# A change to a kernel

A Trainium2 kernel in raw Bass. Each change is traced through the code before it is run; then its result is given, and at the end why.

## The inputs

From the reference program:

~~~python
D_MODEL = 1024
BATCH = 1
SEQ = 256
DEPTH = 4
CHUNK = 64
N_MIXERS = 3
N_LAYERS_A = (DEPTH + 2) // 3
N_LAYERS_B = (DEPTH + 1) // 3
N_LAYERS_C = DEPTH // 3
RMS_EPS = 1e-6
N_MOD = 6
D_FF = -(-8 * D_MODEL // (3 * 256)) * 256
M_D_INNER = 2 * D_MODEL
M_HEAD_DIM = 64
M_HEADS = M_D_INNER // M_HEAD_DIM
M_GROUPS = 8
M_D_STATE = 128
M_D_CONV = 4
M_CONV_DIM = M_D_INNER + 2 * M_GROUPS * M_D_STATE
M_D_IN_PROJ = M_D_INNER + M_CONV_DIM + M_HEADS
R_HEAD_DIM = 64
R_HEADS = D_MODEL // R_HEAD_DIM
R_DECAY_LORA = max(32, int(round(1.8 * D_MODEL ** 0.5 / 32)) * 32)
R_AAA_LORA = max(32, int(round(1.8 * D_MODEL ** 0.5 / 32)) * 32)
R_GATE_LORA = max(32, int(round(0.6 * D_MODEL ** 0.8 / 32)) * 32)
R_GN_EPS = 64e-5
F_HEAD_DIM = 64
F_HEADS = D_MODEL // F_HEAD_DIM
Q_BLOCK = 128
kernel_name = 'hybrid_ssd_rwkv7_fox_adaln_trunk'
~~~

The reference program's inputs, by name, type and shape:

~~~text
x: float32 [1, 256, 1024]
c: float32 [1, 1024]
ada_w: float32 [4, 1024, 6144]
ada_b: float32 [4, 6144]
norm1_w: float32 [4, 1024]
norm2_w: float32 [4, 1024]
ffn_w1: float32 [4, 1024, 2816]
ffn_w3: float32 [4, 1024, 2816]
ffn_w2: float32 [4, 2816, 1024]
m_in_w: float32 [2, 1024, 6176]
m_conv_w: float32 [2, 4, 4096]
m_conv_b: float32 [2, 4096]
m_dt_bias: float32 [2, 32]
m_A_log: float32 [2, 32]
m_D: float32 [2, 32]
m_norm_w: float32 [2, 2048]
m_out_w: float32 [2, 2048, 1024]
r_mix: float32 [1, 6, 1024]
r_w_rkv: float32 [1, 3, 1024, 1024]
r_w0: float32 [1, 1024]
r_w1: float32 [1, 1024, 64]
r_w2: float32 [1, 64, 1024]
r_a0: float32 [1, 1024]
r_a1: float32 [1, 1024, 64]
r_a2: float32 [1, 64, 1024]
r_g1: float32 [1, 1024, 160]
r_g2: float32 [1, 160, 1024]
r_k_k: float32 [1, 1024]
r_k_a: float32 [1, 1024]
r_r_k: float32 [1, 16, 64]
r_lnx_w: float32 [1, 1024]
r_lnx_b: float32 [1, 1024]
r_out_w: float32 [1, 1024, 1024]
f_qkvf_w: float32 [1, 1024, 3088]
f_fgate_b: float32 [1, 16]
f_q_norm_w: float32 [1, 64]
f_k_norm_w: float32 [1, 64]
f_out_w: float32 [1, 1024, 1024]
~~~

## The kernel

This version passes the check below. Parts that the changes do not touch are left out, as marked.

~~~python
from contextlib import ExitStack
import math
import numpy as np
import concourse.bass as bass
from concourse import mybir
ALU = mybir.AluOpType
ACT = mybir.ActivationFunctionType
AX = mybir.AxisListType
F32 = mybir.dt.float32
F32R = mybir.dt.float32r
P = 128
D = 1024
S = 256
DEPTH = 4
KD = D // P
TT = S // P
NB = 512
# ... lines 18 to 24 left out
HD = 64
# ... lines 26 to 28 left out
CH = 64
NC = S // CH
# ... lines 31 to 69 left out
def trunk(nc, t, out):
    with ExitStack() as ctx:
        def sb(name, shape):
            return ctx.enter_context(nc.sbuf_tensor(name, shape, F32))
        def sem(name):
            return ctx.enter_context(nc.semaphore(name))
        base = -(-nc.sbuf_base // 32) * 32
        ARENA = 25600
        arena = sb("arena", [P, ARENA])
        hT = sb("hT", [P, KD, S])
# ... lines 80 to 93 left out
        after = sb("after", [P, P])
# ... lines 95 to 105 left out
        epsc = sb("epsc", [P, 3])
# ... lines 107 to 110 left out
        pend = sb("pend", [P, KD, NC])
# ... lines 112 to 119 left out
        h_lo = part("h_lo", ARENA, KD, S)
# ... lines 121 to 126 left out
        ry_hi = part("ry_hi", 18432, KD, S)
        ry_lo = part("ry_lo", 20480, KD, S)
# ... lines 129 to 131 left out
        def carve(off, *dims):
            n = int(np.prod(dims))
            assert off + n <= ARENA, (off, n)
            v = arena[:, off:off + n]
            if len(dims) == 2:
                v = v.rearrange("p (a b) -> p a b", a=dims[0])
            elif len(dims) == 3:
                v = v.rearrange("p (a b c) -> p a b c", a=dims[0], b=dims[1])
            elif len(dims) == 4:
                v = v.rearrange("p (a b c d) -> p a b c d", a=dims[0], b=dims[1], c=dims[2])
            return v
        vrow = carve(8192, NVT, P)
        nsq = carve(0, KD, S)
        x_rows = carve(2048, TT, D)
        gx = carve(13312, 3, NB)
        ada = carve(ARENA - 6144, 6, D)
        xbcT = carve(0, 32, S)
        xd = carve(8192, TT, M_IN)
        sqz = carve(8192, M_KT, S)
        scT = carve(12288, M_G, 384)
        dec = carve(15360, 3, 384)
        gm = carve(16512, 4, 384)
        m_pieces = part("m_pieces", 18048, TT, 96)
        m_rows = part("m_rows", 18112, 384)
        m_narrow = carve(8192, S)[0:M_H, :]
        f_narrow = carve(10240, S)[0:M_H, :]
        zs = carve(15360, 2, NB)
        rsm = carve(16512, 2, S)
        dtv = carve(18560, 5, TT, M_H)
        fqk = carve(0, 2, KD, S)
        fv = carve(4096, TT, D)
        fsq = carve(8192, 2, NB)
        frs = carve(9216, 2, NB)
        flg = carve(10240, 6, 384)
        fpT = carve(12544, 4, 384)
        fst = carve(14080, 4, 2, R_H)
        ffv = carve(14208, 5, TT, R_H)
        f_pieces = part("f_pieces", 16640, TT, 96)
        f_rows = part("f_rows", 16832, 384)
        A8 = [carve(2048 * i, KD, S) for i in range(8)]
        r_dx, r_xsA, r_xsB, r_s, r_a, r_r, r_k, r_v = A8
        def unsplit(name, off, *shape):
            return nc.alloc_sbuf_tensor_at(name, [P, *shape], F32, offset=w_base + 4 * off)
        NE = 2 * R_H
        r_before, r_P = (unsplit(nm, 2048 * i, NE, CH) for i, nm in enumerate(("r_before", "r_P")))
        r_upto = carve(2048, NE, CH)
        r_KU = unsplit("r_KU", 4096, NE, 2, CH)
# ... lines 179 to 185 stand in the diff
        r_F1 = carve(7680, KD, HD)
        r_hid = carve(18432, 3, S)
        r_vt = hT[:, :, :].rearrange("p a b -> p (a b)").rearrange("p (t d) -> p t d", t=TT)
        r_bt = arena[:, 0:2048].rearrange("p (t d) -> p t d", t=TT)
        r_kt = arena[:, 4096:6144].rearrange("p (t d) -> p t d", t=TT)
        r_xsR, r_xsG = r_v, carve(21504, KD, S)
# ... lines 192 to 197 stand in the diff
        aux_full, aux_free = sem("aux_bank_full"), sem("aux_bank_free")
        woven_full, woven_read = sem("woven_gates_full"), sem("woven_gates_read")
        acc_full, acc_free = sem("acc_full"), sem("acc_free")
        act_step, dve_step, pool_step = sem("act_step"), sem("dve_step"), sem("pool_step")
        landed = [sem(f"slot_landed{i}") for i in range(RING)]
        ada_used, unit_used = sem("ada_slot_used"), sem("unit_used")
        hi_ready, split_ready = sem("unit_hi_ready"), sem("unit_split_ready")
        h_hi_ready, h_split, g_hi_ready, g_split = sem("h_hi_ready"), sem("h_split"), sem("g_hi_ready"), sem("g_split")
        ident_ready = sem("identity_ready")
        wn_split = sem("narrow_weight_split")
        vcol_ready = sem("vectors_ready")
        consts, vec_landed, x_landed, row_landed = sem("consts"), sem("vectors_landed"), sem("x_landed"), sem("rows_landed")
        first_tap = sem("conv_first_tap")
        masks_ready, nbias_landed = sem("masks_ready"), sem("narrow_bias_landed")
        selectors_ready, pieces_ready = sem("selectors_ready"), sem("sum_pieces_ready")
        c_landed, qkw_landed, d_landed, dskip_ready = sem("c_landed"), sem("qk_norm_landed"), sem("d_skip_landed"), sem("d_skip_ready")
        cond_ready, seventh_ready = sem("cond_ready"), sem("seventh_tile_updated")
        mod_ready = [sem(f"mod_ready{i}") for i in range(2)]
        pair_added = sem("square_pair_added")
        nsq_ready, rstd_ready, t_ready, h_ready = sem("norm_squares_ready"), sem("rstd_ready"), sem("scaled_ready"), sem("h_ready")
        rows_act, rows_dve = sem("rows_from_act"), sem("rows_from_dve")
        wdt_landed = sem("narrow_weight_landed")
        dt_e, decay_ready = sem("dt_e"), sem("decay_rates_ready")
        xbc_silu, a_ready, gmat_ready = sem("xbc_silu"), sem("log_decay_ready"), sem("gmat_ready")
        z_ready, yz_ready, sq_ready, rs_ready, yn_ready = (sem("z_ready"), sem("yz_ready"), sem("sq_ready"),
                                                          sem("rs_ready"), sem("yn_ready"))
        yn_done = sem("yn_done")
        f_sq, f_rs, f_qk = sem("fox_sq"), sem("fox_rs"), sem("fox_qk_ready")
        f_max, f_exp, f_norm = sem("fox_max"), sem("fox_exp"), sem("fox_norm")
        xs_ready, xk_ready, k_scaled = sem("rwkv_xs_ready"), sem("rwkv_key_input_ready"), sem("rwkv_key_scaled")
        r_v2a, r_a2v = sem("rwkv_dve_to_act"), sem("rwkv_act_to_dve")
# ... lines 229 to 234 stand in the diff
        def add(key, *parts):
            key_of[key] = len(loads)
            loads.append(parts)
        def slot(n):
            return ring[:, n % RING, :]
        def rows(w, n0, nn):
            return w[:, n0:n0 + nn].rearrange("(k p) n -> p k n", p=P)
        unit_of, n_units = {}, [0]
        def split(key, *parts):
            add(key, *parts)
            unit_of[key_of[key]] = n_units[0]
            n_units[0] += 2
        def load_ada(l, i):
            m, k = divmod(i, 4)
            add(("ada", l, i), (slice(0, SLOT), t["ada_w"][l][256 * k:256 * k + 256, m * D:(m + 1) * D].rearrange(
                "(k p) n -> p k n", p=P), P, D))
        def load_cols(how, key, w, n0):
            how(key, (slice(0, SLOT), rows(w, n0, 256), P, 256))
        def load_down(how, key, w, i):
            how((*key, i), (slice(0, SLOT), w[256 * i:256 * i + 256, :].rearrange("(k p) n -> p k n", p=P), P, D))
# ... lines 255 to 271 left out
        for l in range(DEPTH):
# ... lines 273 to 284 left out
            elif l % 3 == 1:
                for i in range(2):
                    load_cols(add, ("rkv", 1, i), t["r_w_rkv"][0, 1], i * 256)
                add(("g1",), (slice(0, 1280), rows(t["r_g1"][0], 0, LORA_G), P, LORA_G))
                add(("lora",), (slice(0, 512), rows(t["r_w1"][0], 0, LORA), P, LORA),
                    (slice(512, 1024), rows(t["r_a1"][0], 0, LORA), P, LORA),
                    (slice(1024, 2048), t["r_w2"][0], (0, 64), 0),
                    (slice(1024, 2048), t["r_a2"][0], (64, 128), 0))
                for j, i in [(1, 2), (1, 3)] + [(j, i) for j in (0, 2) for i in range(4)]:
                    load_cols(add, ("rkv", j, i), t["r_w_rkv"][0, j], i * 256)
                add(("g2",), (slice(0, 1024), t["r_g2"][0, 0:128], (0, 128), 0),
                    (slice(1024, 2048), t["r_g2"][0, 128:160], (0, 32), 0))
                for i in range(4):
                    load_down(split, ("rout",), t["r_out_w"][0], i)
# ... lines 299 to 316 left out
        rout0 = first_unit("rout", 0)
# ... lines 318 to 331 left out
        def _(pe):
            jobs = {"act": 0, "dve": 0, "aux": 0}
            def open_bank(who):
                n = jobs[who]
                if n >= 2:
                    pe.wait_ge(act_free if who == "act" else dve_free, n - 1)
                return (psum_act if who == "act" else psum_dve)[n % 2]
            def close_bank(who, last):
                jobs[who] += 1
                last.then_inc(act_full if who == "act" else dve_full, 1)
                return jobs[who]
            def open_two(who):
                n = jobs[who]
                if who == "aux":
                    if n >= 3:
                        pe.wait_ge(aux_free, n - 2)
# ... lines 348 to 358 left out
            def open_aux():
                n = jobs["aux"]
                if n >= 4:
                    pe.wait_ge(aux_free, n - 3)
                return psum_acc[n % 4]
            def close_aux(last):
                jobs["aux"] += 1
                last.then_inc(aux_full, 1)
                return jobs["aux"]
# ... lines 368 to 371 left out
            def all_read_out():
                if jobs["act"]:
                    pe.wait_ge(act_free, jobs["act"])
                if jobs["dve"]:
                    pe.wait_ge(dve_free, jobs["dve"])
# ... lines 377 to 384 left out
            def keep_busy(n):
                for _ in range(n):
                    mm(psum_acc[0][:, 0:S], ident[:, :], upto[:, 0:S])
# ... lines 388 to 405 left out
            def down(key, nk, rhs, between, ready=None):
# ... lines 407 to 455 left out
            def first_tiles(who, narrow=False, more=None):
                bn = None
                if narrow and who == "act":
                    if jobs["act"]:
                        pe.wait_ge(act_free, jobs["act"])
# ... lines 461 to 480 left out
                for k in range(KD):
                    low = h_parts(k)[1]
# ... lines 483 to 553 left out
            def norm(l, which):
                bank = []
                def pair(j):
                    if not bank:
                        bank.append(open_bank("act"))
                    added = count["down"] and j < 2
                    if added:
                        pe.wait_ge(pair_added, 2 * (count["down"] - 1) + j + 1)
                    for k in (2 * j,) if added else (2 * j, 2 * j + 1):
                        if not added:
                            pe.wait_ge(nsq_ready, 5 * norms[0] + (j + 1 if j < 3 else k - 2))
                        last = mm(bank[0][:, 0:S], ones[:, :], nsq[:, k, :], k == 0, k == KD - 1)
                    if j < 3:
                        return
                    close_bank("act", last)
                    if l and which == 0:
                        reduce_part(l, 2)
                    if count["down"]:
                        keep_busy(5 if which else 8 if l == 1 else 2)
                    norms[0] += 1
                    count["which"] = which
                    if (l, which) == (1, 0):
                        all_read_out()
                    else:
                        count["split norms"] = count.get("split norms", 0) + 1
                return pair
# ... lines 580 to 600 left out
            def mamba(o):
# ... lines 602 to 608 left out
                if count["down"]:
                    pe.wait_ge(acc_free, 4 * count["down"])
# ... lines 611 to 668 left out
                def square_sums(g):
                    pe.wait_ge(sq_ready, M_G * o + g + 1)
                    b = open_bank("act")
                    mm(b[:, 0:256], ones[:, :], sqz[:, 2 * g, :], True, False)
                    close_bank("act", mm(b[:, 0:256], ones[:, :], sqz[:, 2 * g + 1, :], False, True))
# ... lines 674 to 689 left out
            def fox():
                pe.wait_ge(wn_split, 2)
                note("fox")
                def head_sums(j):
                    pe.wait_ge(f_sq, j + 1)
                    b = open_bank("dve")
                    close_bank("dve", mm(b[:, :], halves[:, :], fsq[:, j % 2, :]))
# ... lines 697 to 732 left out
                pe.wait_ge(acc_free, 4 * count["down"])
                pe.wait_ge(aux_free, jobs["aux"])
# ... lines 735 to 777 left out
            def rwkv():
# ... lines 779 to 877 left out
                def both(pair, lh):
                    n = jobs["aux"]
                    pe.wait_ge(aux_free, n)
# ... lines 881 to 893 left out
                pe.wait_ge(acc_free, 4 * count["down"])
                grown, N_read, P_read, X_read = {}, {}, {}, {}
                def product(lv, pair):
# ... lines 897 to 899 left out
                    else:
                        pe.wait_ge(aux_free, grown[pair])
# ... lines 902 to 977 left out
                for pair in range(2):
                    pe.wait_ge(aux_free, grown[pair])
# ... lines 980 to 988 left out
                mark["solved"] = jobs["dve"]
                solved = jobs["act"]
# ... lines 991 to 993 left out
                read_out("dve", jobs["dve"])
                def chunk_round(banks, chunks, *terms):
                    last = [None, None]
                    for k in range(KD):
                        for n, (lh, rh) in enumerate(terms):
                            for s, c in enumerate(chunks):
                                tt, pr = c // 2, half(c % 2)
                                for q in range(2):
                                    h = 2 * k + q
                                    last[s] = mm(banks[s][half(q), k * HD:(k + 1) * HD], lh(pr, h, tt), rh(pr, h, tt),
                                                 n == 0, n == len(terms) - 1)
                    return last
                def by_head(v):
                    return lambda pr, h, tt: v[pr, tt, h * HD:(h + 1) * HD]
# ... lines 1008 to 1011 left out
                first = jobs["aux"] + 1
                close_two("aux", *chunk_round(open_two("aux"), (0, 1), *states))
                turned = close_two("dve", *chunk_round(open_two("dve"), (2, 1), (G, by_head(r_bt))))
                close_aux(chunk_round((open_aux(),), (2,), *states)[0])
                close_two("dve", *chunk_round(open_two("dve"), (2, 1), (G, by_entry(r_Arb))))
                def carry(c):
                    b = open_aux()
                    for q in range(2):
                        for k in range(KD):
                            last = mm(b[half(q), k * HD:(k + 1) * HD], r_T[c][half(q), k, :], r_St[c][half(q), k, :])
                    return close_aux(last)
                inner = (H, by_entry(r_Arb)), (by_head(r_vt), by_entry(r_upto))
                pe.wait_ge(aux_free, first)
# ... lines 1025 to 1027 left out
                pe.wait_ge(aux_free, second)
                third = carry(2)
                close_two("act", *chunk_round(open_two("act"), (2, 3), *inner))
                b = open_bank("dve")
                close_bank("dve", chunk_round((b,), (3,), (G, by_entry(r_Arb)))[0])
                shifted = jobs["dve"]
                def outer(banks, chunks):
                    last = [None, None]
                    for turn in range(2):
                        for k in range(KD):
                            for s, c in enumerate(chunks):
                                qr = half(turn ^ s)
                                last[s] = mm(banks[s][qr, k * HD:(k + 1) * HD], r_St[c][qr, k, :], Rd[qr, k, tokens(c)])
                    return last
                read_out("dve", shifted - 1)
# ... lines 1043 to 1062 stand in the diff
            close_bank("act", tr(b[:, 0:KD], vrow[0:KD, 0, :], KD))
            pe.wait_ge(masks_ready, 1)
            keep_busy(26)
            pe.wait_ge(vec_landed, 16 * n_vec_dmas)
            for v in range(NVT):
                r = min(P, NVEC - v * P)
                b = open_bank("act")
                close_bank("act", tr(b[:, 0:r], vrow[0:r, v, :], r))
            pe.wait_ge(consts, 1)
            pe.wait_ge(x_landed, 16)
            for j in range(4):
                b = open_bank("act")
# ... lines 1075 to 1077 left out
                close_bank("act", last)
            reduce_part(0, 0)
            first_norm = norm(0, 0)
            for j in range(4):
                first_norm(j)
            keep_busy(3)
            reduce_part(0, 1)
            keep_busy(4)
# ... lines 1086 to 1094 left out
        def _(dve):
# ... lines 1096 to 1098 left out
            def tell(ins, s=dve_step, hold=True):
                counts[s.name] = counts.get(s.name, 0) + 1
                ins.then_inc(s, 1)
                if hold:
                    dve.wait_ge(s, counts[s.name])
            def take():
                dve.wait_ge(dve_full, job[0] + 1)
                return psum_dve[job[0] % 2]
            def give(ins):
                job[0] += 1
                ins.then_inc(dve_free, 1)
                dve.wait_ge(dve_free, job[0])
            aux = [0]
            def take_aux():
                dve.wait_ge(aux_full, aux[0] + 1)
                return psum_acc[aux[0] % 4]
            def give_aux(ins):
                aux[0] += 1
                ins.then_inc(aux_free, 1)
                dve.wait_ge(aux_free, aux[0])
            def flat(v):
                return v.rearrange("p a b -> p (a b)")
            def col(name, i, n=1):
                return vcol[:, COL[name] + i:COL[name] + i + n]
            def wide(name, i, n=KD):
                return col(name, i, n).unsqueeze(2).broadcast_to([P, n, S])
            def adaln(l, i):
# ... lines 1126 to 1128 left out
                for k in range(2):
                    for hf in range(2):
# ... lines 1131 to 1133 left out
                        raw, scale = slot(n)[:, k * D + hf * NB:k * D + (hf + 1) * NB], col("c", 2 * k4 + k)
                        if k4 == 0 and k == 0:
                            ins = V.tensor_scalar(o, raw, scale, None, ALU.mult)
                        else:
                            ins = V.scalar_tensor_tensor(out=o, in0=raw, scalar=scale, in1=o, op0=ALU.mult, op1=ALU.add)
# ... lines 1139 to 1147 left out
            def stream(until):
                if not rwkv_done[0]:
                    until = min(until, before_rwkv)
                while at["load"] < len(loads):
                    n = at["load"]
                    if n in unit_of:
                        while at["unit"] < unit_of[n] + 2:
                            u = at["unit"]
                            if u >= until:
                                return
                            dve.wait_ge(hi_ready, u + 1)
                            raw = unit_view(n, u - unit_of[n])
                            o = w_lo[:, u % UNITS, :]
                            hi = w_hi[:, u % UNITS, :].bitcast(F32)
                            if len(raw.shape) == 3:
                                o, hi = (v.rearrange("p (k c) -> p k c", k=KD) for v in (o, hi))
                            tell(V.tensor_tensor(o, raw, hi, ALU.subtract), split_ready, hold=False)
                            at["unit"] += 1
                        release[n] = (split_ready, unit_of[n] + 2)
                    elif keys[n][0] == "ada":
                        if u_next(n) >= until:
                            return
                        adaln(*keys[n][1:])
                    at["load"] += 1
# ... lines 1172 to 1182 left out
            def reduced_part(l, m, turned=True):
                def pairs(v):
                    return v.rearrange("p (j h) -> p j h", h=2)
                bias = pairs(col("ada_b", 48 * l + 8 * m, KD))
# ... lines 1187 to 1192 left out
                which, scale = divmod(m, 3)
# ... lines 1194 to 1214 left out
            def norm(l, which):
                n = KD * norms[0]
                norms[0] += 1
                dve.wait_ge(rstd_ready, norms[0])
                splits = (l, which) != (1, 0)
                def low(k):
                    dve.wait_ge(h_hi_ready, KD * split_norms[0] + k + 1)
                    tell(V.scalar_tensor_tensor(out=h_lo[:, k, :], in0=hT[:, k, :], scalar=mcol[:, 16 * which + k:16 * which + k + 1],
                                                in1=h_hi2[which][:, k, :].bitcast(F32), op0=ALU.add, op1=ALU.subtract), h_split, hold=False)
                for k in range(KD):
                    tell(V.scalar_tensor_tensor(out=hT[:, k, :], in0=x[:, k, :], scalar=nsc[:, which, k:k + 1], in1=rstd[:, :],
                                                op0=ALU.mult, op1=ALU.mult), t_ready, hold=False)
                if splits:
                    for k in range(KD):
                        low(k)
                    split_norms[0] += 1
# ... lines 1231 to 1249 left out
            def ffn(l):
                f0 = first_unit("up", l, 0, 0)
                def low(i):
                    v = slice(2 * i, 2 * i + 2)
                    dve.wait_ge(g_hi_ready, KF // 2 * l + i + 1)
                    tell(V.tensor_tensor(flat(g_lo[:, v, :]), gx[:, i % 3, :], flat(g_hi[:, v, :]).bitcast(F32), ALU.subtract), g_split, hold=False)
# ... lines 1256 to 1271 left out
            def mamba(o):
# ... lines 1273 to 1278 left out
                for j in range(16):
# ... lines 1280 to 1282 left out
                    for tap in range(1, 4):
                        sft = 3 - (3 - tap)
                        for u in range(2):
                            c = 2 * j + u
                            w = col("m_conv_w", o * 128 + (3 - tap) * 32 + c)
                            ins = V.scalar_tensor_tensor(out=xbcT[:, c, sft:S], in0=b[:, u * S:(u + 1) * S - sft], scalar=w,
# ... lines 1289 to 1300 left out
                for j in range(8):
                    b = take()
                    for tt in range(TT):
                        ins = V.tensor_tensor(xd[:, tt, 256 * j:256 * j + 256].rearrange("p (h d) -> p h d", h=4),
# ... lines 1305 to 1329 left out
                def gated(g):
                    stream(f0 + 32 + 2 * g + UNITS)
                    if g < WOVEN:
                        dve.wait_ge(woven_read, WOVEN * o + g + 1)
                    else:
                        dve.wait_ge(act_free, mark[("zdone", o, g)][0])
                    tell(V.tensor_tensor(flat(xbcT[:, 2 * g:2 * g + 2, :]), flat(xbcT[:, 2 * g:2 * g + 2, :]), zs[:, g % 2, :], ALU.mult), yz_ready)
# ... lines 1337 to 1409 left out
            def rwkv():
# ... lines 1411 to 1450 left out
                for j in range(4):
                    b = take()
                    give(V.tensor_scalar(flat(r_xsB[:, 2 * j:2 * j + 2, :]), b[:, :], 1e-24, None, ALU.max))
                for j in range(4):
                    dve.wait_ge(r_a2v, 3 + j)
                    v = flat(r_xsA[:, 2 * j:2 * j + 2, :])
                    tell(V.tensor_tensor(v, v, flat(r_xsB[:, 2 * j:2 * j + 2, :]), ALU.mult))
                tell(V.scalar_tensor_tensor(out=flat(r_s), in0=flat(r_xsA), scalar=-1.0, in1=flat(r_s), op0=ALU.mult, op1=ALU.mult))
                tell(V.tensor_tensor(flat(r_xsA), flat(r_xsA), flat(r_a), ALU.mult))
                tell(V.tensor_tensor(flat(r_xsA), flat(r_xsA), flat(r_E), ALU.mult), r_v2p)
                dve.wait_ge(r_a2v, 7)
                tell(V.tensor_copy(pend[:, :, :], r_dx[:, :, CH - 1:S:CH]))
                def query(j, s=dve_step):
                    dve.wait_ge(act_free, mark["rproj"][0] + (j + 1 if j < 3 else 6))
                    v = slice(2 * j, 2 * j + 2)
                    tell(V.tensor_tensor(flat(r_r[:, v, :]), flat(r_raw[:, v, :]), flat(r_dx[:, v, :]), ALU.mult), s)
                query(0)
                query(1, r_v2p)
                tell(V.scalar_tensor_tensor(out=r_xsB[:, :, :], in0=r_a[:, :, :], scalar=-1.0, in1=wide("r_k_a", 0), op0=ALU.add, op1=ALU.mult))
                tell(V.scalar_tensor_tensor(out=flat(r_k), in0=flat(r_xsB), scalar=1.0, in1=flat(r_k), op0=ALU.add, op1=ALU.mult))
                query(2)
                def bonus(j):
                    b = take_aux()
                    v = flat(r_v[:, 2 * j:2 * j + 2, :])
                    give_aux(V.tensor_tensor(v, v, b[:, :], ALU.mult))
                def unit(v, u):
                    return v[:, 8 * u:8 * u + 8, :]
                def blocks(b, n=8):
                    return b[:, :].rearrange("p (e d) -> p e d", e=n)
                def every(m, n=8):
                    return m.unsqueeze(1).broadcast_to([P, n, CH])
                def both(pair, near, near_mask, far):
                    for i in range(2):
                        for q in range(2):
                            b = take_aux()[:, :].rearrange("p (e a d) -> p e a d", e=4, a=2)
                            E = slice(8 * (2 * pair + q) + 4 * i, 8 * (2 * pair + q) + 4 * i + 4)
                            tell(V.tensor_tensor(near[:, E, :], b[:, :, 0, :], every(near_mask, 4), ALU.mult))
                            give_aux(V.tensor_tensor(far[:, E, :], b[:, :, 1, :], every(upto_c[:, :], 4), ALU.mult))
                def first_inverses(pair):
                    both(pair, r_Z, level[:, 0, :], r_Arb)
                    for u in (2 * pair, 2 * pair + 1):
                        tell(V.tensor_tensor(unit(r_Z, u), unit(r_Z, u), every(eye_c[:, :]), ALU.add), inverse_ready)
                def product(lv, pair):
                    for h in range(2):
                        b = take()
                        give(V.tensor_tensor(unit(r_P, 2 * pair + h), blocks(b), every(level[:, lv, :]), ALU.mult))
                def grow(pair):
                    for odd in range(2):
                        b = take_aux()
                        v = r_Z[:, 16 * pair + odd:16 * pair + 16:2, :]
                        give_aux(V.tensor_tensor(v, v, blocks(b), ALU.add))
                def between_pairs(lv):
                    if lv == 2:
                        tell(V.tensor_tensor(flat(r_a), flat(r_raw), flat(r_k), ALU.mult))
                        tell(V.tensor_tensor(flat(r_k), flat(r_k), flat(r_E), ALU.mult))
# ... lines 1506 to 1508 left out
                def gated_bonus(j):
                    dve.wait_ge(act_free, mark["gate", j])
                    for k in (2 * j, 2 * j + 1):
                        tell(V.scalar_tensor_tensor(out=r_v[:, k, :], in0=r_v[:, k, :], scalar=col("r_lnx_b", k), in1=r_gate[:, k, :],
                                                    op0=ALU.add, op1=ALU.mult))
# ... lines 1514 to 1525 left out
                def ending(c):
                    return pend[:, :, c:c + 1].broadcast_to([P, KD, HD])
                for pair in range(2):
                    for u in (2 * pair, 2 * pair + 1):
                        b = take()
                        give(V.tensor_copy(r_GH[:, 8 * u + 4:8 * u + 8, :, :], b[:, :].rearrange("p (e a d) -> p e a d", e=4, a=2)))
                gated_bonus(0)
                for c, dst in ((0, r_St[1]), (1, r_F1)):
                    b = take_aux()
                    give_aux(V.tensor_tensor(dst[:, :, :], blocks(b), ending(c), ALU.mult))
# ... lines 1536 to 1541 stand in the diff
                    b = take()
                    cs = slice(c * CH, (c + 1) * CH)
                    give(V.tensor_tensor(r_r[:, :, cs], r_r[:, :, cs], blocks(b), ALU.add))
                shifted(2)
                shifted(1)
                rwkv_done[0] = True
                for c, rest in ((1, r_F1), (2, r_F2)):
                    stream(rout0 + c)
                    b = take_aux()
                    tell(V.tensor_tensor(r_St[c + 1][:, :, :], blocks(b), ending(c), ALU.mult))
# ... lines 1552 to 1581 stand in the diff
            for rounded, exact in ((ident_r, ident[:, :]), (neg_r, neg[:, 0:P]), (sel_r, sel[:, :])):
                tell(V.tensor_copy(rounded[:, :], exact), selectors_ready)
            dve.wait_ge(cond_ready, 1)
            for i in range(8):
                next_part()
                if i == 3:
                    split_narrow(1, M_H)
                if i == 6:
# ... lines 1590 to 1594 left out
            for l in range(DEPTH):
                norm(l, 0)
# ... lines 1597 to 1605 left out
                norm(l, 1)
# ... lines 1607 to 1612 left out
        def _(act):
# ... lines 1614 to 1616 left out
            def tell(ins, s=act_step, hold=True):
                counts[s.name] = counts.get(s.name, 0) + 1
                ins.then_inc(s, 1)
                if hold:
                    act.wait_ge(s, counts[s.name])
            def take():
                act.wait_ge(act_full, job[0] + 1)
                return psum_act[job[0] % 2]
            def give(ins):
                job[0] += 1
                ins.then_inc(act_free, 1)
                act.wait_ge(act_free, job[0])
            def flat(v):
                return v.rearrange("p a b -> p (a b)")
            def col(name, i):
                return vcol[:, COL[name] + i:COL[name] + i + 1]
# ... lines 1633 to 1635 left out
            def stream(until):
                if not rwkv_done[0]:
                    until = min(until, before_rwkv)
                while at[0] < min(until, n_units[0]):
                    u = at[0]
                    n = split_loads[u // 2]
                    if u % 2 == 0:
                        act.wait_ge(landed[n % RING], arrive_at[n])
                    if u >= UNITS:
                        act.wait_ge(*unit_release[u - UNITS])
                    o = w_hi[:, u % UNITS, :]
                    raw = unit_view(n, u % 2)
                    if len(raw.shape) == 3:
                        o = o.rearrange("p (k c) -> p k c", k=KD)
                    tell(A(o, raw, ACT.Copy), hi_ready)
                    at[0] += 1
# ... lines 1652 to 1654 left out
            def norm(l, which):
                for j in range(3):
                    if norms[0]:
                        act.wait_ge(acc_free, 4 * norms[0] - 3 + j)
                    tell(A(flat(nsq[:, 2 * j:2 * j + 2, :]), flat(x[:, 2 * j:2 * j + 2, :]), ACT.Square), nsq_ready, hold=False)
                if norms[0]:
                    act.wait_ge(seventh_ready, norms[0])
                tell(A(nsq[:, 6, :], x[:, 6, :], ACT.Square), nsq_ready, hold=False)
                if norms[0]:
                    act.wait_ge(acc_free, 4 * norms[0])
                tell(A(nsq[:, 7, :], x[:, 7, :], ACT.Square), nsq_ready, hold=False)
                b = take()
                give(A(rstd[:, :], b[:, 0:S], ACT.Ln, scale=1.0 / D, bias=epsc[:, 0:1]))
                tell(A(rstd[:, :], rstd[:, :], ACT.Exp, scale=-0.5), rstd_ready)
                if (l, which) == (0, 0):
                    stream(2)
                act.wait_ge(mod_ready[which], l + 1)
                for k in range(KD):
                    act.wait_ge(t_ready, KD * norms[0] + k + 1)
                    shift = mcol[:, 16 * which + k:16 * which + k + 1]
                    if (l, which) == (1, 0):
                        tell(A(hT[:, k, :], hT[:, k, :], ACT.Identity, bias=shift), h_ready, hold=False)
                    else:
                        tell(A(h_hi2[which][:, k, :], hT[:, k, :], ACT.Identity, bias=shift), h_hi_ready, hold=False)
                norms[0] += 1
            def ffn(l):
                f0 = first_unit("up", l, 0, 0)
                def high(i):
                    act.wait_ge(dve_free, mark[("ffn", l)][1] + i + 1)
                    tell(A(flat(g_hi[:, 2 * i:2 * i + 2, :]), gx[:, i % 3, :], ACT.Copy), g_hi_ready)
# ... lines 1685 to 1708 left out
            def mamba(o):
# ... lines 1710 to 1723 left out
                def first_taps(j):
                    act.wait_ge(dve_full, bank_of(j) + 1)
                    b = psum_dve[bank_of(j) % 2]
                    for u in range(2):
                        c = 2 * j + u
                        tell(A(xbcT[:, c, :], b[:, u * S:(u + 1) * S], ACT.Identity, scale=col("m_conv_w", o * 128 + 96 + c),
                               bias=col("m_conv_b", o * 32 + c)), first_tap)
# ... lines 1731 to 1761 left out
                def gated(g):
                    stream(f0 + 32 + 2 * g + UNITS)
                    if g == 0:
                        act.wait_ge(gmat_ready, M_H * (o + 1))
                    if g >= 2:
                        act.wait_ge(yz_ready, M_G * o + g - 1)
                    if g < WOVEN:
                        act.wait_ge(woven_full, WOVEN * o + g + 1)
                        tell(A(zs[:, g % 2, :], psum_acc[g][:, :], ACT.Silu), woven_read)
                    else:
                        b = take()
                        give(A(zs[:, g % 2, :], b[:, :], ACT.Silu))
# ... lines 1774 to 1847 left out
            def rwkv():
# ... lines 1849 to 1856 left out
                for j in range(4):
                    for dst, w in ((r_s, "r_w0"), (r_a, "r_a0")):
                        b = take()
                        for u in range(2):
                            k = 2 * j + u
                            ins = A(dst[:, k, :], b[:, u * S:(u + 1) * S], ACT.Sigmoid, bias=col(w, k))
                            give(ins) if u else tell(ins)
                def features(dst, j):
                    b = take()
                    give(A(flat(dst[:, 2 * j:2 * j + 2, :]), b[:, :], ACT.Copy))
# ... lines 1867 to 1872 left out
                tell(A(flat(r_s), flat(r_s), ACT.Exp, scale=-E_HALF), r_a2v)
                for j in range(4):
# ... lines 1875 to 1877 left out
                    tell(A(flat(r_xsB[:, 2 * j:2 * j + 2, :]), flat(r_xsA[:, 2 * j:2 * j + 2, :]), ACT.Square), r_a2p)
                tell(A(flat(r_E), flat(r_dx), ACT.Exp, scale=E_HALF), r_a2v)
                features(r_raw, 0)
                for j in range(4):
                    act.wait_ge(dve_free, mark["ksum"][1] + j + 1)
                    v = flat(r_xsB[:, 2 * j:2 * j + 2, :])
                    tell(A(v, v, ACT.Ln))
                    tell(A(v, v, ACT.Exp, scale=-0.5), r_a2v)
                tell(A(flat(r_dx), flat(r_dx), ACT.Exp, scale=-E_HALF), r_a2v)
                features(r_raw, 1)
                features(r_raw, 2)
                def blocks(b):
                    return b[:, :].rearrange("p (e d) -> p e d", e=8)
                def powers(pair):
                    for u in (2 * pair, 2 * pair + 1):
                        b = take()
                        give(A(r_N[:, 8 * u:8 * u + 8, :], blocks(b), ACT.Copy))
                def inverse_turned(pair):
                    for u in (2 * pair, 2 * pair + 1):
                        b = take()
                        give(A(r_X[:, 8 * u:8 * u + 8, :], blocks(b), ACT.Copy))
                def before_values(pair):
                    for u in (2 * pair, 2 * pair + 1):
                        b = take()
                        give(A(r_KU[:, 8 * u:8 * u + 8, 1, :], blocks(b), ACT.Copy))
# ... lines 1903 to 1910 left out
                def gate_out(j):
                    b = take()
                    give(A(flat(r_gate[:, 2 * j:2 * j + 2, :]), b[:, :], ACT.Copy))
                powers(0)
                features(r_raw, 3)
                features(r_v, 0)
                powers(1)
                for lv in range(1, 6):
                    inverse_turned(0)
                    if lv == 1:
                        features(r_v, 1)
                    elif lv == 2:
                        features(r_v, 3)
# ... lines 1924 to 1929 left out
                    if lv == 1:
                        features(r_v, 2)
# ... lines 1932 to 1936 left out
                        tokens(r_kt)
                        before_values(0)
                        before_values(1)
                        gate_out(2)
                for u in range(4):
                    b = take()
                    give(A(r_GH[:, 8 * u:8 * u + 4, :, :], b[:, :].rearrange("p (e a d) -> p e a d", e=4, a=2), ACT.Copy))
                gate_out(3)
# ... lines 1945 to 1968 stand in the diff
            give(A(small[:, 7:8], vcol[:, 0:1], ACT.Copy))
            for name, r, m, p0, tile in vector_parts()[1:]:
                src = t[name].rearrange(VEC_LAYOUT[name]).rearrange("(r p) -> r p", p=P)
                act.dma_start(vrow[p0:p0 + m, tile, :], src[r:r + m, :]).then_inc(vec_landed, 16)
            log_exp_table()
            for dst, src in (
                    (rowb[:, 64:128], t["m_A_log"].rearrange("a h -> (a h)").partition_broadcast(P)),):
# ... lines 1976 to 1993 left out
            for j in range(4):
                b = take()
                give(A(flat(x[:, 2 * j:2 * j + 2, :]), b[:, :], ACT.Copy))
            act.wait_ge(consts, 1)
            for l in range(DEPTH):
                norm(l, 0)
# ... lines 2000 to 2005 left out
                norm(l, 1)
                ffn(l)
            for j in (0, 2):
                b = take()
                give(A(x_rows[:, :, 2 * j * P:(2 * j + 2) * P], b[:, :].rearrange("p (t d) -> p t d", t=TT), ACT.Copy))
                tell(A(small[:, 0:1], epsc[:, 2:3], ACT.Copy), rows_act)
        @block.gpsimd
        def _(pool):
            G = nc.gpsimd
            n = [0]
            def done(ins):
                n[0] += 1
                ins.then_inc(pool_step, 1)
                pool.wait_ge(pool_step, n[0])
            def select(v, pattern, base, mult, fill=0.0, op=ALU.is_ge):
                done(G.affine_select(out=v, in_=v, compare_op=op, fill=fill, base=base, pattern=pattern, channel_multiplier=mult))
            done(G.memset(ident[:, :], 0.0))
            G.affine_select(out=ident[:, :], in_=ident[:, :], compare_op=ALU.not_equal, fill=1.0, base=0,
                            pattern=[[-1, P]], channel_multiplier=1).then_inc(ident_ready, 1)
            pool.dma_start(wnar[:, :, :], t["m_in_w"][0][:, M_IN + M_XBC:].rearrange("(k p) n -> p k n", p=P)).then_inc(wdt_landed, 16)
            done(G.memset(ones[:, :], 1.0))
            done(G.memset(halves[:, :], 0.0))
            done(G.memset(halves[0:64, 0:64], 1.0))
            done(G.memset(halves[64:128, 64:128], 1.0))
            done(G.memset(upto[:, :], 1.0))
            select(upto[:, 0:256], [[1, 256]], 0, -1)
            select(upto[:, 256:384], [[1, P]], 0, -1)
            done(G.memset(after[:, :], 1.0))
            select(after[:, :], [[-1, P]], -1, 1)
            done(G.memset(neg[:, :], 0.0))
            select(neg[:, 0:P], [[-1, P]], 0, 1, NEG)
            select(neg[:, 256:384], [[-1, P]], 0, 1, NEG)
            done(G.tensor_tensor(sel[:, :], ident[:, 0:32], ident[:, 32:64], ALU.add))
            done(G.tensor_tensor(sel[:, :], sel[:, :], ident[:, 64:96], ALU.add))
            G.memset(small[:, 5:6], 0.0).then_inc(masks_ready, 1)
            done(G.memset(epsc[:, 0:1], EPS))
            done(G.memset(epsc[:, 1:2], R_GN_EPS))
            done(G.memset(epsc[:, 2:3], 1.0))
            wide = carve(12288, 8, P)
            for i, dlt in ((6, -1), (7, 0)):
                done(G.tensor_copy(wide[:, i, :], halves[:, :]))
                select(wide[:, i, :], [[1, P]], dlt, -1)
            for lv in range(6):
                s = 1 << lv
                done(G.memset(wide[:, lv, :], 0.0))
# ... lines 2051 to 2070 left out
        def _(sp):
# ... lines 2072 to 2083 left out
            for j in range(4):
                sp.wait_ge(rows_dve if j % 2 else rows_act, j // 2 + 1)
                cs = slice(2 * j * P, (2 * j + 2) * P)
                sp.dma_start(out[0].rearrange("(t p) d -> p t d", p=P)[:, :, cs], x_rows[:, :, cs]).then_inc(out_landed, 16)
# ... lines 2088 to 2107 left out
~~~

## The check

Each version is built for the chip and then run in the instruction-level simulator with its race detector on. The run must end, and the outputs must be finite and agree with the reference within bounds. A version can fail by a data race, a semaphore race, a deadlock, NaN or inf, wrong values, a read of memory that it has not written, or a refusal by the build. The simulator fills memory that was never written with NaN and refuses most reads of bytes that still belong to an earlier tile.

## Change 1, to the kernel above

~~~diff
--- before.py
+++ after.py
@@ -179,7 +179,7 @@
         r_Z = carve(16384, NE, CH)
         r_N, r_Arb, r_X = (carve(18432 + 2048 * i, NE, CH) for i in range(3))
         r_GH = arena[:, 18432:24576].rearrange("p (a e d) -> p e a d", a=3, e=NE)[:, :, 0:3:2, :]
-        r_F2 = carve(16384, KD, HD)
+        r_wgate = carve(16384, KD, S)
         r_key_query = arena[:, 6144:14336].rearrange("p (a x) -> p a x", a=2)
         r_T = {c: carve(24576 + 512 * (c - 1), KD, HD) for c in (1, 2)}
         r_St = {c: carve(6144 + 512 * (c - 1), KD, HD) for c in (1, 2, 3)}
@@ -192,6 +192,7 @@
         r_raw, r_E = unsplit("r_raw", 4096, KD, S), unsplit("r_E", 6144, KD, S)
         r_gate = r_a
         r_hgS = sb("r_hgS", [P, 2, S])
+        r_F2 = r_hgS[:, :, :].rearrange("p a (k d) -> p (a k) d", d=HD)
         part_rows = sb("part_rows", [P, S])
         act_full, act_free = sem("act_bank_full"), sem("act_bank_free")
         dve_full, dve_free = sem("dve_bank_full"), sem("dve_bank_free")
@@ -229,6 +230,7 @@
         r_v2p, r_a2p, inverse_ready = sem("rwkv_dve_to_pe"), sem("rwkv_act_to_pe"), sem("rwkv_first_inverse_ready")
         out_landed = sem("out_landed")
         r_gated = sem("rwkv_result_gated")
+        gate_weighted = sem("rwkv_gate_weighted")
         ry_hi_ready, ry_split = sem("rwkv_y_hi_ready"), sem("rwkv_y_split")
         block = ctx.enter_context(nc.Block())
         loads, key_of = [], {}
@@ -1043,20 +1045,29 @@
                 close_two("dve", *outer(open_two("dve"), (1, 2)))
                 pe.wait_ge(aux_free, third)
                 read_out("dve", shifted)
-                b = open_bank("dve")
-                close_bank("dve", outer((b,), (3,))[0])
-                pe.wait_ge(aux_free, jobs["aux"])
+                close_aux(outer((open_aux(),), (3,))[0])
                 note("gn")
                 read_out("dve", jobs["dve"])
-                for j in range(4):
+                pe.wait_ge(aux_free, jobs["aux"])
+                def head_sums(j):
                     b = open_bank("dve")
                     close_bank("dve", mm(b[:, :], halves[:, :], arena[:, 12288 + NB * j:12288 + NB * (j + 1)]))
-                for j in range(4):
+                def square_sums(j):
                     pe.wait_ge(r_a2p, 4 + j + 1)
                     b = open_bank("act")
                     close_bank("act", mm(b[:, :], halves[:, :], arena[:, NB * j:NB * (j + 1)]))
-                keep_busy(7)
-                down(("rout",), KD, lambda k: (ry_hi[:, k, :], ry_lo[:, k, :]), norm(1, 1), lambda k: pe.wait_ge(ry_split, k // 2 + 1))
+                head_sums(0)
+                head_sums(1)
+                square_sums(0)
+                head_sums(2)
+                square_sums(1)
+                head_sums(3)
+                square_sums(2)
+                def result_ready(k):
+                    if k == 2:
+                        square_sums(3)
+                    pe.wait_ge(ry_split, k // 2 + 1)
+                down(("rout",), KD, lambda k: (ry_hi[:, k, :], ry_lo[:, k, :]), norm(1, 1), result_ready)
             pe.wait_ge(ident_ready, 1)
             pe.wait_ge(c_landed, 16)
             b = open_bank("act")
@@ -1536,6 +1547,8 @@
                 for c in (2, 1):
                     b = take()
                     give(V.tensor_tensor(r_T[c][:, :, :], blocks(b), every(eye_c[:, :]), ALU.add))
+                for j in range(1, 4):
+                    gated_bonus(j)
                 b = take_aux()
                 give_aux(V.tensor_tensor(r_F2[:, :, :], blocks(b), ending(2), ALU.mult))
                 def shifted(c):
@@ -1552,30 +1565,42 @@
                     give_aux(V.tensor_tensor(r_St[c + 1][:, :, :], r_St[c + 1][:, :, :], rest[:, :, :], ALU.add))
                 shifted(3)
                 stream(rout0 + 3)
-                for j in range(1, 4):
-                    gated_bonus(j)
-                for c in range(1, NC):
-                    b = take()
+                def add_state(c, b, done):
                     cs = slice(c * CH, (c + 1) * CH)
                     dve.wait_ge(act_free, mark["chunks"][0] + 5 + c + 1)
-                    give(V.tensor_tensor(r_k[:, :, cs], r_k[:, :, cs], blocks(b), ALU.add))
-                for j in range(4):
+                    done(V.tensor_tensor(r_k[:, :, cs], r_k[:, :, cs], blocks(b), ALU.add))
+                add_state(1, take(), give)
+                add_state(2, take(), give)
+                stream(rout0 + 4)
+                add_state(3, take_aux(), give_aux)
+                stream(rout0 + 5)
+                def centred(j):
                     b = take()
                     v = flat(r_k[:, 2 * j:2 * j + 2, :])
                     give(V.scalar_tensor_tensor(out=v, in0=b[:, :], scalar=-1.0 / HD, in1=v, op0=ALU.mult, op1=ALU.add))
-                    for k in (2 * j, 2 * j + 1):
-                        tell(V.scalar_tensor_tensor(out=r_gate[:, k, :], in0=r_k[:, k, :], scalar=col("r_lnx_w", k), in1=r_gate[:, k, :],
-                                                    op0=ALU.mult, op1=ALU.mult))
-                stream(rout0 + 5)
+                def gated(j):
+                    v = slice(2 * j, 2 * j + 2)
+                    dve.wait_ge(gate_weighted, 2 * j + 2)
+                    tell(V.tensor_tensor(flat(r_gate[:, v, :]), flat(r_k[:, v, :]), flat(r_wgate[:, v, :]), ALU.mult))
+                def ended(j):
+                    dve.wait_ge(r_a2v, 8 + j)
+                    v = slice(2 * j, 2 * j + 2)
+                    tell(V.tensor_tensor(flat(r_k[:, v, :]), flat(r_gate[:, v, :]), flat(r_dx[:, v, :]), ALU.mult))
+                    tell(V.tensor_tensor(flat(r_k[:, v, :]), flat(r_k[:, v, :]), flat(r_v[:, v, :]), ALU.add), r_gated)
                 def low(j):
                     v = slice(2 * j, 2 * j + 2)
                     dve.wait_ge(ry_hi_ready, j + 1)
                     tell(V.tensor_tensor(flat(ry_lo[:, v, :]), flat(r_k[:, v, :]), flat(ry_hi[:, v, :]).bitcast(F32), ALU.subtract), ry_split, hold=False)
-                for j in range(4):
-                    dve.wait_ge(r_a2v, 8 + j)
-                    v = slice(2 * j, 2 * j + 2)
-                    tell(V.tensor_tensor(flat(r_k[:, v, :]), flat(r_gate[:, v, :]), flat(r_dx[:, v, :]), ALU.mult))
-                    tell(V.tensor_tensor(flat(r_k[:, v, :]), flat(r_k[:, v, :]), flat(r_v[:, v, :]), ALU.add), r_gated)
+                centred(0)
+                centred(1)
+                gated(0)
+                centred(2)
+                ended(0)
+                centred(3)
+                low(0)
+                for j in range(1, 4):
+                    gated(j)
+                    ended(j)
                     low(j)
                 stream(rout0 + KD + UNITS - 3)
             dve.wait_ge(masks_ready, 1)
@@ -1945,24 +1970,43 @@
                 act.wait_ge(dve_full, mark["solved"])
                 rwkv_done[0] = True
                 stream(rout0 + 2)
+                for k in range(KD):
+                    tell(A(r_wgate[:, k, :], r_gate[:, k, :], ACT.Identity, scale=col("r_lnx_w", k)), gate_weighted)
                 for c in range(NC):
                     b = take()
                     give(A(r_k[:, :, c * CH:(c + 1) * CH], blocks(b), ACT.Copy))
                     if c % 2:
                         stream(rout0 + 3 + c // 2)
                 stream(rout0 + UNITS)
-                for j in range(4):
+                def squared(j):
                     act.wait_ge(dve_free, mark["gn"][1] + j + 1)
                     tell(A(flat(r_dx[:, 2 * j:2 * j + 2, :]), flat(r_k[:, 2 * j:2 * j + 2, :]), ACT.Square), r_a2p)
-                for j in range(4):
+                def log_variance(j):
                     b = take()
+                    give(A(flat(r_dx[:, 2 * j:2 * j + 2, :]), b[:, :], ACT.Ln, scale=1.0 / HD, bias=epsc[:, 1:2]))
+                def inverse_deviation(j):
                     v = flat(r_dx[:, 2 * j:2 * j + 2, :])
-                    give(A(v, b[:, :], ACT.Ln, scale=1.0 / HD, bias=epsc[:, 1:2]))
                     tell(A(v, v, ACT.Exp, scale=-0.5), r_a2v)
-                for j in range(4):
+                def high(j):
                     act.wait_ge(r_gated, j + 1)
                     v = slice(2 * j, 2 * j + 2)
                     tell(A(flat(ry_hi[:, v, :]), flat(r_k[:, v, :]), ACT.Copy), ry_hi_ready)
+                squared(0)
+                squared(1)
+                log_variance(0)
+                inverse_deviation(0)
+                squared(2)
+                log_variance(1)
+                high(0)
+                inverse_deviation(1)
+                squared(3)
+                log_variance(2)
+                inverse_deviation(2)
+                high(1)
+                log_variance(3)
+                inverse_deviation(3)
+                high(2)
+                high(3)
                 stream(rout0 + KD + UNITS - 2)
             b = take()
             tell(A(vcol[:, 0:KD], b[:, 0:KD], ACT.Silu), cond_ready)
~~~

### Trace

1. Hunks in order.
- Arena: `r_F2` leaves offset 16384. `r_wgate = carve(16384, KD, S)` takes words 16384 to 18431.
- `r_F2` becomes a view of `r_hgS`.
- One new semaphore, `gate_weighted`.
- PE: `outer` for chunk 3 moves from a dve bank to an aux bank. Head sums and square sums interleave, `keep_busy(7)` goes, and `square_sums(3)` is issued inside `down` at k == 2.
- DVE: `gated_bonus(1..3)` moves ahead of the `r_F2` write. The state additions, streams, centring, gating and low parts are reordered.
- ACT: eight `r_wgate` writes are added. Square, Ln, Exp and high part are interleaved.

2. Shapes. `r_hgS` is [P, 2, 256]. With d=64, k=4, so `p (a k) d` is [P, 8, 64], which is `[P, KD, HD]`. Its 512 words per partition suffice. `r_wgate` is 8·256 = 2048 words, ending at 18432 inside the arena. `r_hgS` is created before the view. The new Identity takes SBUF in and out and a [P,1] scale. `first_taps` already gives Identity such a scale, and the Trainium skill's ScalarE page allows a per-partition pointer scale.

3. Who else owns 16384..18431? `r_Z` is exactly 32·64 = 2048 words there, and `r_v` ends at 16384. Could ACT overwrite `r_Z` under a PE read? ACT first takes its four `r_GH` banks, then `gate_out(3)`, then `act.wait_ge(dve_full, mark["solved"])`. That mark is taken after the loop over both pairs that follows `pe.wait_ge(aux_free, grown[pair])`. The later printed products use `r_GH`, `r_Arb`, `r_upto`, `r_vt`, `r_bt`, `r_St` and `r_T`, not `r_Z`. PE matmuls complete in program order by the skill's tensor engine page. The DVE `grow` writes reach ACT through aux_free and dve_full. `ry_hi` starts at 18432, so it does not touch `r_wgate`.

4. `r_F2` in `r_hgS`: are the gate matmuls finished reading? The g2 matmul lines are left out. Before the write DVE now runs `gated_bonus(3)`, whose first line is `dve.wait_ge(act_free, mark["gate", j])`, so the last gate bank has been computed and copied. `r_F2` is written from the third aux bank of this phase and read as `rest` for c = 2. It has no stale reader.

5. Does moving `gated_bonus(1..3)` overwrite `r_v` too soon, or hang? The bonus products use earlier aux jobs, and DVE takes aux jobs in order. It has already taken the two banks for `r_St[1]` and `r_F1`, so all bonuses are finished. `gate_out(3)` follows four ACT copies that need nothing from this part of DVE. PE needs `aux_free >= first` before the carry, and DVE has already given that. No cycle appears.

6. `r_gate`: eight ACT reads raise `gate_weighted` to 8. `gated(0)` waits for 2 and overwrites tiles 0 and 1. `gated(1)` waits for 4 and `gated(3)` for 8. DVE's own bonus reads were held by `tell`. Each wait matches the two tiles read and written.

7. Aux accounting. PE aux jobs from `first` are state 0, state 1, state 2, carry(1), carry(2), outer(3). DVE takes `r_St[1]`, `r_F1`, `r_F2`, c=1, c=2, `add_state(3)`. Both orders have six. `open_aux` waits for the job four earlier, and `third` was already waited for. The dve jobs are T for chunks 2 and 1, Arb 2 and 1, Arb 3, and outer 1 and 2. DVE takes `r_T` twice, `shifted` 2, 1, 3, then `add_state` 1 and 2. Again they agree. `note("gn")` now follows one fewer dve job, and `mark["gn"][1] + j + 1` still names `centred(j)`.

8. Can head sums read `r_k` before chunk 3 is added? That addition no longer raises dve_free, but `pe.wait_ge(aux_free, jobs["aux"])` stands before `head_sums(0)`. It also frees the psum_acc banks before `down`. `add_state(3)` waits for the act copy at offset 5+3+1, covering four `r_GH` banks, one gate bank and four chunk banks.

9. Do the earlier DVE streams wait on ACT in a cycle? `stream(rout0 + 4)` needs high parts through rout0+3. ACT's c = 3 calls `stream(rout0 + 4)` after its last chunk copy, and PE issues that bank before outer. `stream(rout0 + 5)` needs unit rout0+4, which comes from ACT's `stream(rout0 + UNITS)`. UNITS is not printed. In the old order the same DVE wait preceded every `r_gated` increment while ACT stood waiting for `r_gated`. The passing version therefore requires UNITS of at least 5. ACT reaches that call without needing centring. The ring-slot release that waits for unit rout0+3 gains an earlier split.

10. First interleaved trip. With hs0 and hs1 issued, DVE runs `centred(0)`, `centred(1)`. ACT squares 0 and 1, making r_a2p 5 and 6 after the earlier four. PE sq0 waits for 5, then ACT Ln 0 and Exp 0 bring r_a2v from 7 to 8. DVE `gated(0)` follows, and `centred(2)` needs hs2, whose bank wait is hs0's release. `ended(0)` gets 8 and makes r_gated 1. PE sq1 waits for 6, and hs3 waits for hs1's release.

11. Middle trip. ACT `squared(2)` waits for `centred(2)`. Ln 1 uses sq1. `high(0)` waits for r_gated 1, already supplied without Exp 1. Exp 1 makes r_a2v 9. DVE `centred(3)` uses hs3, allowing `squared(3)`. PE sq2 waits for r_a2p 7 and Ln 0's release. Ln 2 and Exp 2 follow. DVE `low(0)`, `gated(1)` and `ended(1)` supply `high(1)`, then `low(1)`.

12. Last trip: could `down` hold up sq3? At k = 0 and 1 it needs ry_split 1, which `low(0)` supplies before sq3. At k = 2 `square_sums(3)` comes before the wait for ry_split 2. It needs r_a2p 8 and Ln 1's release, both obtained in step 11. Then Ln 3, Exp 3 and `high(2)` run. `low(2)` is needed only at k = 4 and `low(3)` at k = 6. Units 0 to 4 are already split, and later streams follow `high(3)` and `low(3)`, which PE waits do not block.

13. Would sq3 disturb `down`? It uses psum_act, while the down sums use psum_acc. The norm's `pair` opens its act bank on demand and waits for `pair_added`, which belongs to finished down output. Lines 407 to 455 are left out, so whether `ready(k)` is called once per k is not shown. The printed call fits a single pass over k.

14. Data overlap. Squares go into `r_dx`, words 0 to 2047, which is also `r_bt`. `squared(j)` waits for centring, itself behind a head sum issued after all chunk products. Ln j rewrites only the two tiles its finished sq bank read. `ended(j)` waits for 8+j, after ACT's square read of `r_k`. `ry_hi` and `ry_lo` overlay `r_GH` and `r_Arb`, whose PE reads precede hs0. The next norm writes `nsq` over `r_dx` after `high(3)`, hence after `ended(3)`.

15. Arithmetic: k·(w·gate)·inverse deviation replaces (k·w·gate)·inverse deviation, a rounding difference only. Removing `keep_busy(7)` removes no data or increment that anything waits on.

16. No fault follows from the printed lines. The riskiest new access is `r_wgate` over `r_Z`, closed by `act.wait_ge(dve_full, mark["solved"])`. The remaining doubt is the unseen body of `down` with a callback that now issues a bank job. The forecast is a pass.

Verdict before the run: it passes the check (chance of passing: 87 in 100).

### Result

The version passed the check. It also gave the right result on a Trainium2 chip.

## Why change 1 passed

A near version failed with a data race:

~~~text
RaceCondition: Single-core race (core 0)
WRITE(r_wgate_69) without proper synchronization with prior op READ(hT) which is PE instruction #4876, but this WRITE is only synchronized with PE instructions through #4871.
Prior Instruction I-5571 :  PE Matmult out=[dt.float32@psum_acc0_set:[[512, 64], [1, 64]]] in=[dt.float32@hT_set:[[2048, 64], [1, 64]], dt.float32@arena_set+4096:[[25600, 64], [1, 64]]] start_tensor_calc=False stop_tensor_calc=True tile_size=(64, 64) tile_position=(0, 0) 
[cut]
~~~

From that version to this one:

~~~diff
--- before.py
+++ after.py
@@ -180,5 +180,5 @@
         r_N, r_Arb, r_X = (carve(18432 + 2048 * i, NE, CH) for i in range(3))
         r_GH = arena[:, 18432:24576].rearrange("p (a e d) -> p e a d", a=3, e=NE)[:, :, 0:3:2, :]
-        r_F2 = carve(16384, KD, HD)
+        r_wgate = carve(16384, KD, S)
         r_key_query = arena[:, 6144:14336].rearrange("p (a x) -> p a x", a=2)
         r_T = {c: carve(24576 + 512 * (c - 1), KD, HD) for c in (1, 2)}
@@ -193,5 +193,5 @@
         r_gate = r_a
         r_hgS = sb("r_hgS", [P, 2, S])
-        r_wgate = nc.alloc_sbuf_tensor_at("r_wgate", [P, KD, S], F32, offset=base + 4 * ARENA)
+        r_F2 = r_hgS[:, :, :].rearrange("p a (k d) -> p (a k) d", d=HD)
         part_rows = sb("part_rows", [P, S])
         act_full, act_free = sem("act_bank_full"), sem("act_bank_free")
~~~

The easiest place to break is ACT's early `r_wgate` write. It starts after `act.wait_ge(dve_full, mark["solved"])`. That count comes from a PE job issued before the chunk products, so it covers PE reads up to the solve and none after it.

With `r_wgate = carve(16384, KD, S)` the write lands on words 16384 to 18431, the old `r_Z`. The printed PE products after `mark["solved"]` name `r_vt`, `r_bt`, `r_Arb`, `r_upto`, `r_T`, `r_St` and, through definitions that are left out, `G`, `H`, `Rd` and `states`. None of them names `r_Z`, and the pass bears out that the same wait is enough. `r_F2` had to leave 16384, because ACT's gates would overlap it. In `r_hgS` it is written after `gated_bonus(3)` has waited for the last gate bank.

The near version put `r_wgate` at `offset=base + 4 * ARENA`. The message shows that this is `hT`, which `r_vt` still views. The named Matmult reads `hT` and arena word 4096, where `r_kt` lies, and writes `psum_acc0`: likely the first state product. It is PE instruction #4876, while the write was ordered only through #4871, a point before the states.

The deciding rule is from the message and code: a wait orders a write only after PE instructions up to its count, so a buffer read later cannot be reused there.

The trace in hindsight. The forecast was right. Step 3 decided it: `r_Z` has no printed PE reader after the solve. Steps 7 and 10 to 12 cover bank orders and interleaving; recounted, six aux jobs and seven dve jobs match, and `r_a2v` goes from 7 to 8. Step 3 rested partly on left-out lines around `mark["solved"]` and on the unseen definitions of `G`, `H`, `Rd` and `states` (that `r_GH` is among the operands is inferred), step 4 on the unseen g2 matmul, and step 13 on the unseen `down` body. The pass settles these doubts for the simulator, and the chip gave the right result too.

To carry over. When a new early write on one engine reuses another tensor's bytes, list every later read of those bytes through every alias, and check that the count the writer waits for is raised after the last of them.
